# A change to a kernel

A Trainium2 kernel in Tile. Each change is traced through the code before it is run; then its result is given, and at the end why.

## The inputs

From the reference program:

~~~python
D_MODEL = 1024
BATCH = 1
SEQ = 1024
DEPTH = 1
MEM_LEN = 256
SSM_WIDTH = D_MODEL // 2
SSM_GROUP = 16
SSM_GROUPS = SSM_WIDTH // SSM_GROUP
SSM_STATE = 64
SSM_LOG_STEP_MIN = math.log(1e-3)
SSM_LOG_STEP_MAX = math.log(1e-1)
GLA_WIDTH = D_MODEL - SSM_WIDTH
GLA_HEADS = 4
GLA_DV = GLA_WIDTH // GLA_HEADS
GLA_DK = GLA_DV // 2
GLA_KEY_WIDTH = GLA_HEADS * GLA_DK
GLA_GATE_RANK = 16
GLA_TAU = 16.0
GLA_CHUNK = 16
MIX_WIDTH = SSM_WIDTH + GLA_WIDTH
IN_COLS = SSM_WIDTH + 2 * GLA_KEY_WIDTH + 2 * GLA_WIDTH + GLA_GATE_RANK
MEM_HEADS = 4
MEM_HEAD_DIM = D_MODEL // MEM_HEADS
D_FF = 4 * D_MODEL
DN_ALPHA = (2.0 * DEPTH) ** 0.25
DN_BETA = (8.0 * DEPTH) ** -0.25
LN_EPS = 1e-5
kernel_name = "hybrid_s5_gla_memxattn_deepnorm"
~~~

The reference program's inputs, by name, type and shape:

~~~text
x: float32 [1, 1024, 1024]
mem: float32 [1, 256, 1024]
emb_ln_g: float32 [1024]
emb_ln_b: float32 [1024]
mem_ln_g: float32 [1024]
mem_ln_b: float32 [1024]
w_in: float32 [1, 1024, 2064]
ssm_lam_re: float32 [1, 32, 64]
ssm_lam_im: float32 [1, 32, 64]
ssm_log_step: float32 [1, 32]
ssm_b_re: float32 [1, 32, 64, 16]
ssm_b_im: float32 [1, 32, 64, 16]
ssm_c_re: float32 [1, 32, 16, 64]
ssm_c_im: float32 [1, 32, 16, 64]
ssm_d: float32 [1, 32, 16]
w_glu: float32 [1, 512, 512]
b_glu: float32 [1, 512]
w_gate_up: float32 [1, 16, 256]
b_gate: float32 [1, 256]
gla_norm_g: float32 [1, 512]
w_out: float32 [1, 1024, 1024]
ln1_g: float32 [1, 1024]
ln1_b: float32 [1, 1024]
w_mq: float32 [1, 1024, 1024]
w_mkv: float32 [1, 1024, 2048]
w_mo: float32 [1, 1024, 1024]
ln2_g: float32 [1, 1024]
ln2_b: float32 [1, 1024]
w_ff1: float32 [1, 1024, 4096]
w_ff2: float32 [1, 4096, 1024]
ln3_g: float32 [1, 1024]
ln3_b: float32 [1, 1024]
~~~

## The kernel

This version passes the check below. Parts that the changes do not touch are left out, as marked.

~~~python
from contextlib import ExitStack
import concourse.bass as bass
import concourse.tile as tile
from concourse import mybir
from concourse._compat import with_exitstack
F32 = mybir.dt.float32
F32R = mybir.dt.float32r
I32 = mybir.dt.int32
U8 = mybir.dt.uint8
AF = mybir.ActivationFunctionType
ALU = mybir.AluOpType
AX = mybir.AxisListType
PSUM = bass.MemoryType.PSUM
DRAM = bass.MemoryType.DRAM
P = 128
D = 1024
SEQ = 1024
NT = SEQ // P
MEM = 256
NG = 32
NJ = NG // 2
SH = 16
T = 8
EPS = 1e-5
ALPHA = 2.0 ** 0.25
TAU = 16.0
LEVELS = (1, 2, 4, 8, 16, 32, 64)
MAGIC = 12582912.0
# ... lines 29 to 37 left out
):
    nc = tc.nc
    V = nc.vector
    A = nc.scalar
    G = nc.gpsimd
    PE = nc.tensor
    x, mem, out = x[0], mem[0], out[0]
    w_in, w_glu, w_gate_up, w_out = w_in[0], w_glu[0], w_gate_up[0], w_out[0]
    w_mq, w_mkv, w_mo, w_ff1, w_ff2 = w_mq[0], w_mkv[0], w_mo[0], w_ff1[0], w_ff2[0]
    dram = ctx.enter_context(tc.tile_pool(name="dram", bufs=1, space=DRAM))
    h0_d = dram.tile([SEQ, D], F32, name="h0_d")
    v_d = dram.tile([SEQ, 512], F32, name="v_d")
    sr_d = dram.tile([SEQ, 512], F32, name="sr_d")
    a_d = dram.tile([D, D], F32, name="a_d")
    vw_d = dram.tile([D, D], F32, name="vw_d")
    glr_d = dram.tile([32, SEQ], F32, name="glr_d")
    taps_d = dram.tile([NJ // 2, SH, 2, 2, 2 * P], F32, name="taps_d")
    const = ctx.enter_context(tc.tile_pool(name="const", bufs=1))
    small = ctx.enter_context(tc.tile_pool(name="small", bufs=4))
    rowp = ctx.enter_context(tc.tile_pool(name="rowp", bufs=1))
    rawp = ctx.enter_context(tc.tile_pool(name="rawp", bufs=4))
    wp = ctx.enter_context(tc.tile_pool(name="wp", bufs=5))
    arena = ctx.enter_context(tc.tile_pool(name="arena", bufs=9))
    stage = ctx.enter_context(tc.tile_pool(name="stage", bufs=2))
    psp = ctx.enter_context(tc.tile_pool(name="psp", bufs=2, space=PSUM))
    def slot(name, shape, dtype=F32):
        return arena.tile(shape, dtype, tag="s", name=name)
    def bank(tag="d", shape=(P, 512)):
        return psp.tile(list(shape), F32, tag=tag, bufs={"d": 3, "s": 3, "g": 2}[tag], name="ps_" + tag)
    def ts(e, o, i, s1, s2=None, op0=ALU.mult, op1=None):
        if s2 is None:
            e.tensor_scalar(out=o, in0=i, scalar1=s1, scalar2=None, op0=op0)
        else:
            e.tensor_scalar(out=o, in0=i, scalar1=s1, scalar2=s2, op0=op0, op1=op1)
    def tt(e, o, a, b, op):
        e.tensor_tensor(out=o, in0=a, in1=b, op=op)
    def stt(e, o, a, s, b, op0, op1):
        e.scalar_tensor_tensor(out=o, in0=a, scalar=s, in1=b, op0=op0, op1=op1)
    def act(o, i, f=AF.Copy, **kw):
        A.activation(out=o, in_=i, func=f, **kw)
    def split(hi, lo, src, scale=None, e=nc.vector):
        if scale is None:
            act(hi, src)
            tt(e, lo, src, hi.bitcast(F32), ALU.subtract)
        else:
            act(hi, src, scale=scale)
            stt(V, lo, src, scale, hi.bitcast(F32), ALU.mult, ALU.subtract)
    P3 = ((0, 0), (0, 1), (1, 0))
    def mm3(o, lhs, rhs, first, last):
        for n, (i, j) in enumerate(P3):
            PE.matmul(o, lhs(i), rhs(j), start=first and n == 0, stop=last and n == 2)
    def rsqrt(e, y, v, t):
        ts(e, y.bitcast(I32), v.bitcast(I32), -0.5, 1597463007.0, ALU.mult, ALU.add)
        for _ in range(3):
            stt(e, t, y, -0.5, y, ALU.mult, ALU.mult)
            tt(e, t, t, v, ALU.mult)
            stt(e, y, t, 1.5, y, ALU.add, ALU.mult)
    def rsqrt1(y, v, eps, t):
        vh, w = t[:, 0:1], t[:, 1:2]
        ts(V, vh, v, eps, -0.5, ALU.add, ALU.mult)
        ts(V, y.bitcast(I32), vh.bitcast(I32), -0.5, 1597463007.0 - 2.0 ** 30 - 2.0 ** 22, ALU.mult, ALU.add)
        for _ in range(3):
            stt(V, w, y, vh, y, ALU.mult, ALU.mult)
            stt(V, y, w, 1.5, y, ALU.add, ALU.mult)
    ident = const.tile([P, P], F32, name="ident")
    G.memset(ident, 0.0)
    G.affine_select(out=ident, in_=ident, compare_op=ALU.not_equal, fill=1.0, base=0,
                    pattern=[[-1, P]], channel_multiplier=1)
    def weight(src, shape, e=nc.vector):
        raw = rawp.tile(shape, F32, tag="raw", name="raw")
        nc.sync.dma_start(out=raw, in_=src)
        hl = wp.tile([P, 2] + list(shape[1:]), F32R, tag="w", name="hl")
        split(hl[:, 0], hl[:, 1], raw, e=e)
        return hl
    def wcols(src, k0, c0):
        return weight(src[k0 * P:(k0 + 2) * P, c0:c0 + 512].rearrange("(k p) n -> p k n", p=P), [P, 2, 512])
    def ln_rows(g, b):
        r = rowp.tile([P, 2, D], F32, tag="row", name="row")
        for i, v in enumerate((g, b)):
            if len(v.shape) == 1:
                v = v.rearrange("(o n) -> o n", o=1)
            nc.sync.dma_start(out=r[:, i, :], in_=v.to_broadcast([P, D]))
        return r
    def layer_norm(xt, rows):
        st = small.tile([P, 2, 6], F32, tag="st", name="st")
        mv = small.tile([P, 2], F32, tag="mv", name="mv")
        tq = small.tile([P, 3], F32, tag="tq", name="tq")
        for i in range(2):
            V.bn_stats(out=st[:, i, :], in_=xt[:, i * 512:(i + 1) * 512])
        V.bn_aggr(out=mv, in_=st)
        rsqrt1(tq[:, 0:1], mv[:, 1:2], EPS, tq[:, 1:3])
        stt(V, xt, xt, mv[:, 0:1], rows[:, 0, :], ALU.subtract, ALU.mult)
        lo_, hi_ = slice(0, 512), slice(512, D)
        stt(V, xt[:, lo_], xt[:, lo_], tq[:, 0:1], rows[:, 1, lo_], ALU.mult, ALU.add)
        act(xt[:, hi_], xt[:, hi_], scale=tq[:, 0:1])
        tt(G, xt[:, hi_], xt[:, hi_], rows[:, 1, hi_], ALU.add)
    def transposes(src_ap, dst):
        for b in range(2):
            pt = bank("s", (P, 4, P))
            for j in range(4):
                PE.transpose(pt[:, j, :], src_ap(4 * b + j), ident)
            hi, lo = dst(b)
            split(hi, lo, pt)
# ... lines 141 to 152 left out
    def h0(k, hl):
        return h0T[k // 4][hl][:, k % 4, :]
    def mem_proj(c0):
        ws = [weight(w_mkv[kk * 512:(kk + 1) * 512, c0:c0 + 256].rearrange("(k p) n -> p k n", p=P), [P, 4, 256], G)
              for kk in range(2)]
        ps = bank("d", (P, 2, MEM))
        for dk in range(2):
            for k in range(8):
                mm3(ps[:, dk, :], lambda i: ws[k // 4][:, i, k % 4, dk * P:(dk + 1) * P],
                    lambda j: mnT[:, j, k, :], k == 0, k == 7)
        o = stage.tile([P, 2, 2, MEM], F32R, tag="kv", bufs=1, name="kvT")
        split(o[:, 0], o[:, 1], ps)
        return o
    def mem_head(h, tag="d"):
        kT = mem_proj(h * 256)
        for ch in range(2):
            raw = rawp.tile([P, 4, 256], F32, tag="raw", name="wq")
            nc.sync.dma_start(out=raw, in_=w_mq[ch * 512:(ch + 1) * 512, h * 256:(h + 1) * 256]
                              .rearrange("(k p) n -> p k n", p=P))
            wq = wp.tile([P, 2, 2, 512], F32R, tag="w", name="wqT")
            for dk in range(2):
                ps = bank(tag, (P, 4, P))
                for ck in range(4):
                    PE.transpose(ps[:, ck, :], raw[:, ck, dk * P:(dk + 1) * P], ident)
                split(wq[:, 0, dk, :], wq[:, 1, dk, :], ps.rearrange("p a c -> p (a c)"))
            for c2 in range(2):
                ps = bank("d", (P, 2, MEM))
                for c in range(2):
                    ck = c2 * 2 + c
                    for dk in range(2):
                        mm3(ps[:, c, :], lambda i: wq[:, i, dk, ck * P:(ck + 1) * P],
                            lambda j: kT[:, j, dk, :], dk == 0, dk == 1)
                st = stage.tile([P, 2, MEM], F32, tag="rt", bufs=2, name="ast")
                act(st, ps)
                r0 = ch * 512 + c2 * 256
                nc.sync.dma_start(out=a_d[r0:r0 + 256, h * 256:(h + 1) * 256].rearrange("(c p) m -> p c m", p=P),
                                  in_=st)
        vT = mem_proj(D + h * 256)
        for n in range(2):
            wo = weight(w_mo[h * 256:(h + 1) * 256, n * 512:(n + 1) * 512].rearrange("(k p) n -> p k n", p=P),
                        [P, 2, 512], G)
            for mt in range(2):
                ps = bank()
                for dk in range(2):
                    mm3(ps, lambda i: vT[:, i, dk, mt * P:(mt + 1) * P], lambda j: wo[:, j, dk, :],
                        dk == 0, dk == 1)
                st = stage.tile([P, 512], F32, tag="rt", bufs=2, name="vst")
                act(st, ps)
                r0 = h * 256 + mt * P
                nc.sync.dma_start(out=vw_d[r0:r0 + P, n * 512:(n + 1) * 512], in_=st)
    mem_head(0, "g")
    def z_block(w, tok, t, epi):
        po = bank()
        for k in range(8):
            mm3(po, lambda i: tok(h0(k, i), t), lambda j: w[k // 2][:, j, k % 2, :], k == 0, k == 7)
        epi(t, po)
    def z_tm(w, tok, epi):
        for t in range(NT):
            z_block(w, tok, t, epi)
    def tok_block(ap, t):
        return ap[:, t * P:(t + 1) * P]
    def tok_stride(ap, t):
        return ap.rearrange("p (c t) -> p t c", t=T)[:, t, :]
    rows = ln_rows(emb_ln_g, emb_ln_b)
    wr = [wcols(w_in, 2 * kp, 1536) for kp in range(4)]
    xs = [slot("xs0", [P, 4, D])]
    h0T = [[slot(f"h0T{kh}{hl}", [P, 4, SEQ], F32R) for hl in range(2)] for kh in range(2)]
    U = slot("U", [P, NG, T, SH])
    ng = U.rearrange("p g t h -> p (g t h)")[:, 0:512]
    nc.sync.dma_start(out=ng, in_=gla_norm_g.to_broadcast([P, 512]))
    ts(G, ng, ng, 0.5)
    xs.append(slot("xs1", [P, 4, D]))
    def r_epi(t, po):
        th_ = stage.tile([P, 512], F32, tag="rt", bufs=2, name="rt")
        act(th_, po, AF.Tanh, scale=0.5)
        stt(V, th_, th_, 1.0, po, ALU.add, ALU.mult)
        tt(G, th_, th_, ng, ALU.mult)
        nc.sync.dma_start(out=sr_d[t * P:(t + 1) * P, :], in_=th_)
    def embed(tk):
        xt = xs[tk // 4][:, tk % 4, :]
        nc.sync.dma_start(out=xt, in_=x[tk * P:(tk + 1) * P, :])
        layer_norm(xt, rows)
        nc.sync.dma_start(out=h0_d[tk * P:(tk + 1) * P, :], in_=xt)
        transposes(lambda k: xt[:, k * P:(k + 1) * P],
                   lambda b: tuple(h0T[b][hl][:, :, tk * P:(tk + 1) * P] for hl in range(2)))
    for tk in range(NT):
        embed(tk)
        if tk:
            z_block(wr, tok_block, tk - 1, r_epi)
    z_block(wr, tok_block, NT - 1, r_epi)
    wu = [wcols(w_in, 2 * kp, 0) for kp in range(4)]
    z_tm(wu, tok_stride, lambda t, po: act(U[:, :, t, :], po.rearrange("c (g h) -> c g h", h=SH)))
    qk = slot("qk", [P, 4, SEQ])
    G.memset(qk[:, 0, 0:1], 0.0)
    mask = const.tile([P, 9, 64], U8, name="mask")
    prm_s = slot("prm", [P, 4096])
    mk = prm_s[:, 1792:1792 + 5 * P].rearrange("p (a t) -> p a t", a=5)
    ii, jj, xf, gt, ge = (mk[:, i, :] for i in range(5))
    ii, jj = ii.bitcast(I32), jj.bitcast(I32)
    G.iota(ii, pattern=[[1, P]], base=0, channel_multiplier=0)
    G.iota(jj, pattern=[[0, P]], base=0, channel_multiplier=1)
    tt(V, gt, ii, jj, ALU.is_gt)
    tt(V, ii, ii, jj, ALU.bitwise_xor)
    tt(V, xf, ii, gt, ALU.mult)
    def right(ap, s, two):
        return ap.rearrange("p (n w s) -> p n w s", w=2, s=s)[:, :, two, :]
    for li, s in enumerate(LEVELS):
        ts(V, ge, xf, float(s), op0=ALU.is_ge)
        stt(V, mask[:, li, :].rearrange("p (n s) -> p n s", s=s), right(xf, s, 1), float(2 * s),
            right(ge, s, 1), ALU.is_lt, ALU.mult)
    for two in range(2):
        V.tensor_copy(mask[:, 7 + two, :].rearrange("p (n s) -> p n s", s=1), right(ident, 1, two))
    par = rowp.tile([P, 2176], F32, tag="row", name="par")
    par_n = [0]
    def keep(*dims):
        n = 1
        for d in dims:
            n *= d
        o = par_n[0]
        par_n[0] += n
        names = "abcd"[:len(dims)]
        return par[:, o:o + n].rearrange("p (" + " ".join(names) + ") -> p " + " ".join(names),
                                         **dict(zip(names, dims)))
    scr = prm_s[:, 0:1024].rearrange("p (a j) -> p a j", j=NJ)
    scr_n = [0]
    def pt(n=1):
        i = scr_n[0]
        scr_n[0] += n
        return scr[:, i, :] if n == 1 else scr[:, i:i + n, :]
    e = V
    pm = stage.tile([P, P], F32, tag="cn", name="pm")
    lst = const.tile([P, 2], F32, name="lst")
# ... lines 285 to 288 left out
    G.tensor_copy(out=pm[64:80, :].rearrange("j (g p) -> j g p", g=2),
                  in_=lst[64:80, :].unsqueeze(2).to_broadcast([16, 2, 64]))
# ... lines 291 to 294 left out
    lr, li, ls = prm[:, 0, :], prm[:, 2, :], prm[:, 4, :]
    C2 = keep(2, NJ, SH)
    cps = bank("g", (P, 4, P))
    for ri, c in enumerate((ssm_c_re, ssm_c_im)):
        for jh in range(2):
            cn = stage.tile([P, P], F32, tag="cn", name="cn")
# ... lines 301 to 312 left out
    def exp_parts(z):
        zc, n, r, em, sc, kk = etmp
        ex, ex1 = pt(), pt()
        ts(e, zc, z, 88.0, -90.0, ALU.min, ALU.max)
        ts(e, n, zc, LOG2E, MAGIC, ALU.mult, ALU.add)
        ts(e, n, n, MAGIC, op0=ALU.subtract)
# ... lines 319 to 328 left out
        return ex, ex1
    def cmul(e, o_re, o_im, a_re, a_im, b_re, b_im, t):
        tt(e, o_re, a_re, b_re, ALU.mult)
        tt(e, t, a_im, b_im, ALU.mult)
        tt(e, o_re, o_re, t, ALU.subtract)
        tt(e, o_im, a_re, b_im, ALU.mult)
        tt(e, t, a_im, b_re, ALU.mult)
        tt(e, o_im, o_im, t, ALU.add)
# ... lines 337 to 343 left out
    ts(e, kk, kk, MAGIC, op0=ALU.subtract)
# ... lines 345 to 356 left out
    stt(e, sn, sn, 1.0, hh, ALU.add, ALU.mult)
    ts(e, cs, x2, 1.0 / f[16])
    for i, sg in ((14, -1), (12, 1), (10, -1), (8, 1), (6, -1), (4, 1), (2, -1)):
        stt(e, cs, cs, sg / f[i], x2, ALU.add, ALU.mult)
    ts(e, cs, cs, 1.0, op0=ALU.add)
    stt(e, cm1, sn, -2.0, sn, ALU.mult, ALU.mult)
    stt(e, sn, sn, 2.0, cs, ALU.mult, ALU.mult)
    ts(e, cs, cm1, 1.0, op0=ALU.add)
    e = G
    pw = keep(2, 9, NJ)
    tw = pt(4)
    G.memset(pw[:, 0, 0, :], 1.0)
# ... lines 369 to 401 left out
    nre, den, fre, fim = (pt() for _ in range(4))
# ... lines 403 to 414 left out
    tt(e, hh, nre, li, ALU.mult)
    tt(e, fim, fim, hh, ALU.subtract)
    tt(e, fim, fim, den, ALU.mult)
    Bb = keep(2, NJ, SH)
    b2 = prm_s[:, 1024:1792].rearrange("p (r j h) -> p r j h", r=3, j=NJ)
    for ri, b in enumerate((ssm_b_re, ssm_b_im)):
        nc.sync.dma_start(out=b2[:, ri], in_=b[0].rearrange("(j g) p h -> (g p) j h", g=2))
    cmul(e, Bb[:, 0], Bb[:, 1], b2[:, 0], b2[:, 1], fre.unsqueeze(2).to_broadcast([P, NJ, SH]),
         fim.unsqueeze(2).to_broadcast([P, NJ, SH]), b2[:, 2])
    NB = 2
    Ub = U.rearrange("c g t h -> c (g t h)").rearrange("c (b t f) -> c b t f", b=NJ // NB, t=T)
    class Batch:
        def __init__(self, bt):
            sa = slot("s5", [P, 4096])
            def region(o, pat, **kw):
                n = 1
                for v in kw.values():
                    n *= v
                return sa[:, o:o + n].rearrange(pat, **kw)
# ... lines 434 to 447 left out
        uT, Mt, Wt, wtmp, Sz, rot, rs, Vt, tmp, tmp9, Bz = (getattr(s, n_) for n_ in
            ('uT', 'Mt', 'Wt', 'wtmp', 'Sz', 'rot', 'rs', 'Vt', 'tmp', 'tmp9', 'Bz'))
# ... lines 450 to 498 left out
        uT, Mt, Wt, wtmp, Sz, rot, rs, Vt, tmp, tmp9, Bz = (getattr(s, n_) for n_ in
            ('uT', 'Mt', 'Wt', 'wtmp', 'Sz', 'rot', 'rs', 'Vt', 'tmp', 'tmp9', 'Bz'))
# ... lines 501 to 542 left out
        act(gl1, gl1, AF.Tanh, scale=0.7978845608028654)
        uo = Ub[:, bt].rearrange("c t (g h) -> c g t h", h=SH)
        ts(V, gl1, gl1, 1.0, op0=ALU.add)
# ... lines 546 to 555 left out
        for th in range(2):
# ... lines 557 to 561 left out
    wg_raw = stage.tile([P, 8, 16], F32, tag="cn", name="wg_raw")
    nc.sync.dma_start(out=wg_raw, in_=w_in[:, 2048:2064].rearrange("(k p) n -> p k n", p=P))
    wg = wp.tile([P, 8, 32], F32R, tag="w", name="wg")
    split(wg[:, :, 0:16], wg[:, :, 16:32], wg_raw)
    for th in range(2):
        po = bank()
# ... lines 568 to 571 left out
        gst = stage.tile([32, 512], F32, tag="rt", bufs=2, name="gst")
# ... lines 573 to 575 left out
    def v_epi(t, po):
        vs = stage.tile([P, 512], F32, tag="rt", bufs=2, name="vs")
        act(vs, po)
        nc.sync.dma_start(out=v_d[t * P:(t + 1) * P, :], in_=vs)
    z_tm(wv, tok_block, v_epi)
    g1 = slot("g1", [P, 4096])
    g2 = slot("g2", [P, 4096])
    g3 = slot("g3", [P, 4096])
    Y = [None, slot("Y1", [P, 4, SEQ])]
    Pc = g1[:, 0:2048].rearrange("p (a t) -> p a t", a=2)
    glr, wup = g2[:, 0:SEQ], g2[:, SEQ:SEQ + 256]
    bgate = const.tile([P, 2], F32, name="bgate")
    nc.sync.dma_start(out=bgate, in_=b_gate.rearrange("o (t p) -> p (o t)", p=P))
    G.memset(g2[:, 0:SEQ + 256], 0.0)
    nc.sync.dma_start(out=glr[0:32, :], in_=glr_d)
    for r in range(2):
        nc.sync.dma_start(out=wup[16 * r:16 * r + 16, :], in_=w_gate_up)
    for a in range(2):
        for th in range(2):
            po = bank()
            PE.matmul(po, wup[:, a * P:(a + 1) * P], glr[:, th * 512:(th + 1) * 512], start=True, stop=True)
            t1 = g1[:, 2048 + a * 1024 + th * 512:][:, 0:512]
            act(t1, po, AF.Abs, bias=bgate[:, a:a + 1])
            act(t1, t1, AF.Exp, scale=-1.0)
            ts(V, Pc[:, a, th * 512:(th + 1) * 512], po, bgate[:, a:a + 1], 0.0, ALU.add, ALU.min)
    for a in range(2):
        t1 = g1[:, 2048 + a * 1024:][:, 0:1024]
        act(t1, t1, AF.Ln, bias=1.0)
        tt(V, Pc[:, a, :], Pc[:, a, :], t1, ALU.subtract)
    y1f = Y[1].rearrange("p k t -> p (k t)")
    rw = rowp.tile([P, 2048], F32, tag="row", name="rw")
    def half(ap, *dims):
        return ap.rearrange("p (a t) -> p a t", a=2)
    EX = [[half(z) for z in (g1[:, 2048:3072], g3[:, 0:1024])], [half(y1f[:, z:z + 1024]) for z in (0, 1024)]]
    XR = [[z.rearrange("p (a h t) -> p a h t", a=2, h=2) for z in zs]
          for zs in ((g2[:, 0:1024], g2[:, 1024:2048]), (y1f[:, 2048:3072], y1f[:, 3072:4096]))]
    Rc = [half(z) for z in (g1[:, 3072:4096], rw[:, 0:1024])]
    Am = [z.rearrange("p (c h t) -> p c h t", c=4, h=4) for z in (g2[:, 2048:4096], g3[:, 2048:4096])]
    Sz = g3[:, 1024:1536].rearrange("p (a h v) -> p a h v", a=2, h=2)
    ktm_ = [g3[:, z:z + 256] for z in (1536, 1792)]
    on_ = [rw[:, z:z + 512] for z in (1024, 1536)]
    G.memset(g2[:, 0:2048], 0.0)
    G.memset(y1f[:, 2048:4096], 0.0)
    for hb in range(2):
        G.memset(Rc[hb], 0.0)
        G.memset(Am[hb], 0.0)
    G.memset(Sz, 0.0)
    nx = [0, 0]
    def pick(ap, s, two):
        return ap.rearrange("p a (n w s) -> p a n w s", w=2, s=s)[:, :, :, two, :]
    def parts(hb):
        t0 = hb * 512
        return qk[:, 0:2, t0:t0 + 512], qk[:, 2:4, t0:t0 + 512], Pc[:, :, t0:t0 + 512], Rc[hb]
    def scores(hb, stat, xr, mi, s, two):
        for cp in range(2):
            ps = bank("g", (P, 2, 4, 64))
            for c in range(2):
                cc = 2 * cp + c
                for a in range(2):
                    PE.matmul(ps[:, c, 2 * a:2 * a + 2, :], stat[:, a, cc * P:(cc + 1) * P],
                              xr[:, a, :, cc * 64:(cc + 1) * 64], start=True, stop=True)
            o = Am[hb][:, 2 * cp:2 * cp + 2].rearrange("p c h (n w s) -> p (c h) n w s", w=2, s=s)[:, :, :, two, :]
            m = mask[:, mi, :].rearrange("p (n s) -> p n s", s=s).unsqueeze(1).to_broadcast([P, 8, 64 // s, s])
            V.copy_predicated(o, m, ps.rearrange("p c h (n s) -> p (c h) n s", s=s))
    def diagonal(hb, two):
        q, k, pc, rc = parts(hb)
        xr = XR[hb][nx[hb] % 2]
        nx[hb] += 1
        for h in range(2):
            pr_ = slice(64 * h, 64 * h + 64)
            act(xr[pr_, :, h, :], pick(q[pr_], 1, two)[:, :, :, 0])
        scores(hb, k, xr, 7 + two, 1, two)
    def level(hb, li, s):
        q, k, pc, rc = parts(hb)
        xr, ex = XR[hb][nx[hb] % 2], EX[hb][nx[hb] % 2]
        nx[hb] += 1
        act(pick(ex, s, 1), pick(pc, s, 1), AF.Exp, scale=1.0 / TAU)
        for h in range(2):
            pr_ = slice(64 * h, 64 * h + 64)
            tt(V, xr[pr_, :, h, :].rearrange("p a (n s) -> p a n s", s=s), pick(q[pr_], s, 1),
               pick(ex[pr_], s, 1), ALU.mult)
        if s > 1:
            act(pick(ex, s, 0), pick(rc, s, 0), AF.Exp, scale=1.0 / TAU)
            tt(G, pick(ex, s, 0), pick(ex, s, 0), pick(k, s, 0), ALU.mult)
        scores(hb, ex if s > 1 else k, xr, li, s, 1)
        last = [pick(pc, s, w)[:, :, :, s - 1:s].to_broadcast([P, 2, 256 // s, s]) for w in range(2)]
        tt(G, pick(rc, s, 0), pick(rc, s, 0), last[1], ALU.add)
        tt(G, pick(pc, s, 1), pick(pc, s, 1), last[0], ALU.add)
    dec = [small.tile([P, 2, 4], F32, tag="dec", name="dec") for hb in range(2)]
    def finish(hb):
        q, k, pc, rc = parts(hb)
        act(pc, pc, AF.Exp, scale=1.0 / TAU)
        V.tensor_copy(dec[hb], pc.rearrange("p a (c t) -> p a c t", c=4)[:, :, :, P - 1])
        tt(V, pc, pc, q, ALU.mult)
        act(rc, rc, AF.Exp, scale=1.0 / TAU)
        tt(G, rc, rc, k, ALU.mult)
    for two in range(2):
        for hb in range(2):
            diagonal(hb, two)
    for li, s in enumerate(LEVELS):
        for hb in range(2):
            level(hb, li, s)
    for hb in range(2):
        finish(hb)
    glu = slot("glu", [P, 4096])
    glu_s = glu[:, 0:2048].bitcast(F32R).rearrange("p (b i k c) -> p b i k c", b=2, i=2, k=4)
    v_ = [glu[:, z:z + 512] for z in (2048, 2560)]
    sr_ = [glu[:, z:z + 512] for z in (3072, 3584)]
    Y[0] = slot("Y0", [P, 4, SEQ])
    wgl = [wcols(w_glu, 2 * kp, 0) for kp in range(2)]
    bglu = const.tile([P, 512], F32, name="bglu")
    nc.sync.dma_start(out=bglu, in_=b_glu.to_broadcast([P, 512]))
    def glu_in(t):
        gps = bank("s", (P, 4, P))
        for k in range(8):
            if k % 2 == 0:
                PE.transpose(gps[0:64, k // 2, :], Ub[:, k, t, :], ident)
            else:
                PE.matmul(gps[64:128, k // 2, :], Ub[:, k, t, :], ident, start=True, stop=True)
        gT = glu_s[:, t % 2]
        split(gT[:, 0], gT[:, 1], gps)
        po = bank()
        for k in range(4):
            mm3(po, lambda i: gT[:, i, k, :], lambda j: wgl[k // 2][:, j, k % 2, :], k == 0, k == 3)
        sg = stage.tile([P, 512], F32, tag="rt", bufs=2, name="sg")
        stt(V, sg, po, 0.5, bglu, ALU.mult, ALU.add)
        act(sg, sg, AF.Tanh, scale=0.5)
        sg8 = sg.rearrange("c (b f) -> c b f", b=8)
        stt(V, sg8, sg8, 1.0, Ub[:, :, t, :], ALU.add, ALU.mult)
        return sg
    def glu_out(t, sg):
        yp = bank("s", (P, 4, P))
        for k in range(4):
            PE.transpose(yp[:, k, :], sg[:, k * P:(k + 1) * P], ident)
        act(Y[0].rearrange("p k (c t) -> p k c t", t=T)[:, :, :, t], yp, scale=0.25)
    pend = []
    for t in range(T):
        pend.append((t, glu_in(t)))
        if len(pend) > 1:
            glu_out(*pend.pop(0))
    for z in pend:
        glu_out(*z)
    def gla_chunk(tk):
        hb, c = tk // 4, tk % 4
        q, k, qs, ks = parts(hb)
        cs_ = slice(c * P, (c + 1) * P)
        ktm, on, sr, vt = ktm_[tk % 2], on_[tk % 2], sr_[tk % 2], v_[tk % 2]
        nc.sync.dma_start(out=vt, in_=v_d[tk * P:(tk + 1) * P, :])
        nc.sync.dma_start(out=sr, in_=sr_d[tk * P:(tk + 1) * P, :])
        if tk < NT - 1:
            kp_ = bank("s", (P, 2, P))
            for a in range(2):
                PE.transpose(kp_[:, a, :], ks[:, a, cs_], ident)
            act(ktm.rearrange("p (a d) -> p a d", a=2), kp_)
        po = bank("s", (P, 4, P))
        for a in range(2):
            if tk:
                PE.matmul(po[:, 2 * a:2 * a + 2, :], qs[:, a, cs_], Sz[:, a], start=True, stop=False)
            for h in (2 * a, 2 * a + 1):
                PE.matmul(po[:, h, :], Am[hb][:, c, h, :], vt[:, h * P:(h + 1) * P],
                          start=tk == 0, stop=tk == 0 or h % 2 == 1)
        if tk < NT - 1:
            up = bank("s", (P, 2, 2, P))
            for a in range(2):
                PE.matmul(up[:, a], ktm[:, a * P:(a + 1) * P], vt[:, a * 256:(a + 1) * 256], start=True, stop=True)
            for a in range(2):
                for h in range(2):
                    pr_ = slice(64 * h, 64 * h + 64)
                    stt(V, Sz[pr_, a, h, :], Sz[pr_, a, h, :], dec[hb][pr_, a, c:c + 1], up[pr_, a, h, :],
                        ALU.mult, ALU.add)
        sq = small.tile([P, 12], F32, tag="sq", name="sq")
        for h in range(4):
            act(on[:, h * P:(h + 1) * P], po[:, h, :], AF.Square, accum_out=sq[:, h:h + 1])
        ts(V, sq[:, 0:4], sq[:, 0:4], 1.0 / P, EPS, ALU.mult, ALU.add)
        rsqrt(V, sq[:, 4:8], sq[:, 0:4], sq[:, 8:12])
        on4 = on.rearrange("p (h v) -> p h v", h=4)
        tt(V, on4, po, sq[:, 4:8].unsqueeze(2).to_broadcast([P, 4, P]), ALU.mult)
        tt(G, on, on, sr, ALU.mult)
        return tk, on
    def gla_out(tk, on):
        yp = bank("s", (P, 4, P))
        for h in range(4):
            PE.transpose(yp[:, h, :], on[:, h * P:(h + 1) * P], ident)
        act(Y[1][:, :, tk * P:(tk + 1) * P], yp)
    pend = []
    for tk in range(NT):
        pend.append(gla_chunk(tk))
        if len(pend) > 1:
            gla_out(*pend.pop(0))
    for z in pend:
        gla_out(*z)
    for h in range(1, 4):
        mem_head(h)
    def new_act(name):
        return [[slot(f"{name}{kh}{th}", [P, 2, 4, 512], F32R) for th in range(2)] for kh in range(2)]
    class Act:
        def __init__(self, name):
            self.t, self.name = {}, name
        def __call__(self, kh, th):
            if (kh, th) not in self.t:
                self.t[kh, th] = slot(f"{self.name}{kh}{th}", [P, 2, 4, 512], F32R)
            return self.t[kh, th]
        def lhs(self, k, i, t):
            return self(k // 4, t // 4)[:, i, k % 4, (t % 4) * P:(t % 4 + 1) * P]
        def rhs(self, k, j, th):
            return self(k // 4, th)[:, j, k % 4, :]
        def dst(self, t):
            return lambda b: tuple(self(b, t // 4)[:, hl, :, (t % 4) * P:(t % 4 + 1) * P] for hl in range(2))
    def dense(a, wsrc, epi):
        late = None
        for n in range(2):
            w = [wcols(wsrc, 2 * kp, n * 512) for kp in range(4)]
            for t in range(NT):
                po = bank()
                for k in range(8):
                    mm3(po, lambda i: a.lhs(k, i, t), lambda j: w[k // 2][:, j, k % 2, :], k == 0, k == 7)
                if late:
                    late()
                late = epi(n, t, po)
        if late:
            late()
    ya = Act("y")
    for kh in range(2):
        for th in range(2):
            for c in range(2):
                o = ya(kh, th)
                split(o[:, 0, 2 * c:2 * c + 2, :], o[:, 1, 2 * c:2 * c + 2, :],
                      Y[kh][:, 2 * c:2 * c + 2, th * 512:(th + 1) * 512])
    R = [slot(f"R{th}", [P, 4, D]) for th in range(2)]
    def res(t):
        return R[t // 4][:, t % 4, :]
    for t in range(NT):
        nc.sync.dma_start(out=res(t), in_=h0_d[t * P:(t + 1) * P, :])
    def post_norm(nxt, rows):
        def epi(n, t, po):
            r = res(t)[:, n * 512:(n + 1) * 512]
            stt(V, r, r, ALPHA, po, ALU.mult, ALU.add)
            if n == 1:
                layer_norm(res(t), rows)
                return lambda: transposes(lambda k: res(t)[:, k * P:(k + 1) * P], nxt.dst(t))
        return epi
    h1 = Act("h1")
    dense(ya, w_out, post_norm(h1, ln_rows(ln1_g, ln1_b)))
    pa = Act("p")
    def softmax_epi(n, t, po):
        sm = small.tile([P, 3, 2], F32, tag="sm", name="sm")
        V.reduce_max(out=sm[:, 0, :], in_=po.rearrange("p (h m) -> p h m", h=2), axis=AX.X)
        ts(V, sm[:, 0, :], sm[:, 0, :], -1.0 / 16.0)
        pr_ = stage.tile([P, 2, MEM], F32, tag="rt", bufs=2, name="prob")
        for h in range(2):
            act(pr_[:, h, :], po[:, h * MEM:(h + 1) * MEM], AF.Exp, scale=1.0 / 16.0, bias=sm[:, 0, h:h + 1],
                accum_out=sm[:, 1, h:h + 1])
        V.reciprocal(sm[:, 2, :], sm[:, 1, :])
        tt(V, pr_, pr_, sm[:, 2, :].unsqueeze(2).to_broadcast([P, 2, MEM]), ALU.mult)
        def late():
            pt_ = bank("s", (P, 4, P))
            for b in range(4):
                PE.transpose(pt_[:, b, :], pr_[:, b // 2, (b % 2) * P:(b % 2 + 1) * P], ident)
            hi, lo = pa.dst(t)(n)
            split(hi, lo, pt_)
        return late
    dense(h1, a_d, softmax_epi)
    h2 = Act("h2")
    dense(pa, vw_d, post_norm(h2, ln_rows(ln2_g, ln2_b)))
    rows3 = ln_rows(ln3_g, ln3_b)
    NGRP = 16
    def up(g):
        gT = slot("gT", [P, 2, 2, SEQ], F32R)
        w1 = [weight(w_ff1[:, fc * P:(fc + 1) * P].rearrange("(k p) n -> p k n", p=P), [P, 8, P])
              for fc in (2 * g, 2 * g + 1)]
        for th in range(2):
            for f_ in range(2):
                po = bank()
                for k in range(8):
                    mm3(po, lambda i: w1[f_][:, i, k, :], lambda j: h2.rhs(k, j, th), k == 0, k == 7)
                rl = stage.tile([P, 512], F32, tag="rt", bufs=2, name="rl")
                act(rl, po, AF.Relu)
                tt(G, rl, rl, rl, ALU.mult)
                split(gT[:, f_, 0, th * 512:(th + 1) * 512], gT[:, f_, 1, th * 512:(th + 1) * 512], rl)
        return gT
# ... lines 856 to 877 left out
_INS = ['x', 'mem', 'emb_ln_g', 'emb_ln_b', 'mem_ln_g', 'mem_ln_b', 'w_in', 'ssm_lam_re', 'ssm_lam_im',
# ... lines 879 to 881 left out
_OUTS = [((1, 1024, 1024), 'float32')]
def kernel(**inputs):
# ... lines 884 to 890 left out
    for name in _INS:
# ... lines 892 to 895 left out
        args.append(nc.dram_tensor(f"in_{name}_dram", a.shape, _mybir.dt.from_np(a.dtype), kind="ExternalInput").ap())
    for i, (shape, dtype) in enumerate(_OUTS):
        dt = _mybir.dt.from_np(_np.dtype(dtype))
        args.append(nc.dram_tensor(f"out_{i}_dram", shape, dt, kind="ExternalOutput").ap())
# ... lines 900 to 905 left out
~~~

## The check

Each version is built for the chip and then run in the instruction-level simulator with its race detector on. The run must end, and the outputs must be finite and agree with the reference within bounds. A version can fail by a data race, a semaphore race, a deadlock, NaN or inf, wrong values, a read of memory that it has not written, or a refusal by the build. The simulator fills memory that was never written with NaN and refuses most reads of bytes that still belong to an earlier tile. Tile gives a tile its slot at its first write; tiles of one tag take their slots in the order in which the code first writes them, while other ready work may be reordered; a deadlock over slots is found when the kernel is built.

## Change 1, to the kernel above

~~~diff
--- before.py
+++ after.py
@@ -163,7 +163,7 @@
         o = stage.tile([P, 2, 2, MEM], F32R, tag="kv", bufs=1, name="kvT")
         split(o[:, 0], o[:, 1], ps)
         return o
-    def mem_head(h, tag="d"):
+    def mem_k(h, tag="d"):
         kT = mem_proj(h * 256)
         for ch in range(2):
             raw = rawp.tile([P, 4, 256], F32, tag="raw", name="wq")
@@ -187,6 +187,7 @@
                 r0 = ch * 512 + c2 * 256
                 nc.sync.dma_start(out=a_d[r0:r0 + 256, h * 256:(h + 1) * 256].rearrange("(c p) m -> p c m", p=P),
                                   in_=st)
+    def mem_v(h):
         vT = mem_proj(D + h * 256)
         for n in range(2):
             wo = weight(w_mo[h * 256:(h + 1) * 256, n * 512:(n + 1) * 512].rearrange("(k p) n -> p k n", p=P),
@@ -200,7 +201,6 @@
                 act(st, ps)
                 r0 = h * 256 + mt * P
                 nc.sync.dma_start(out=vw_d[r0:r0 + P, n * 512:(n + 1) * 512], in_=st)
-    mem_head(0, "g")
     def z_block(w, tok, t, epi):
         po = bank()
         for k in range(8):
@@ -213,15 +213,23 @@
         return ap[:, t * P:(t + 1) * P]
     def tok_stride(ap, t):
         return ap.rearrange("p (c t) -> p t c", t=T)[:, t, :]
+    def load_x(th):
+        for i in range(4):
+            tk = th * 4 + i
+            nc.sync.dma_start(out=xs[th][:, i, :], in_=x[tk * P:(tk + 1) * P, :])
+    mem_k(0, "g")
+    xs = [slot("xs0", [P, 4, D])]
+    load_x(0)
     rows = ln_rows(emb_ln_g, emb_ln_b)
-    wr = [wcols(w_in, 2 * kp, 1536) for kp in range(4)]
-    xs = [slot("xs0", [P, 4, D])]
     h0T = [[slot(f"h0T{kh}{hl}", [P, 4, SEQ], F32R) for hl in range(2)] for kh in range(2)]
     U = slot("U", [P, NG, T, SH])
     ng = U.rearrange("p g t h -> p (g t h)")[:, 0:512]
     nc.sync.dma_start(out=ng, in_=gla_norm_g.to_broadcast([P, 512]))
     ts(G, ng, ng, 0.5)
     xs.append(slot("xs1", [P, 4, D]))
+    load_x(1)
+    mem_v(0)
+    wr = [wcols(w_in, 2 * kp, 1536) for kp in range(4)]
     def r_epi(t, po):
         th_ = stage.tile([P, 512], F32, tag="rt", bufs=2, name="rt")
         act(th_, po, AF.Tanh, scale=0.5)
@@ -230,7 +238,6 @@
         nc.sync.dma_start(out=sr_d[t * P:(t + 1) * P, :], in_=th_)
     def embed(tk):
         xt = xs[tk // 4][:, tk % 4, :]
-        nc.sync.dma_start(out=xt, in_=x[tk * P:(tk + 1) * P, :])
         layer_norm(xt, rows)
         nc.sync.dma_start(out=h0_d[tk * P:(tk + 1) * P, :], in_=xt)
         transposes(lambda k: xt[:, k * P:(k + 1) * P],
@@ -240,11 +247,7 @@
         if tk:
             z_block(wr, tok_block, tk - 1, r_epi)
     z_block(wr, tok_block, NT - 1, r_epi)
-    wu = [wcols(w_in, 2 * kp, 0) for kp in range(4)]
-    z_tm(wu, tok_stride, lambda t, po: act(U[:, :, t, :], po.rearrange("c (g h) -> c g h", h=SH)))
-    qk = slot("qk", [P, 4, SEQ])
-    G.memset(qk[:, 0, 0:1], 0.0)
-    mask = const.tile([P, 9, 64], U8, name="mask")
+    mask = const.tile([P, 7, 64], U8, name="mask")
     prm_s = slot("prm", [P, 4096])
     mk = prm_s[:, 1792:1792 + 5 * P].rearrange("p (a t) -> p a t", a=5)
     ii, jj, xf, gt, ge = (mk[:, i, :] for i in range(5))
@@ -256,12 +259,11 @@
     tt(V, xf, ii, gt, ALU.mult)
     def right(ap, s, two):
         return ap.rearrange("p (n w s) -> p n w s", w=2, s=s)[:, :, two, :]
-    for li, s in enumerate(LEVELS):
+    V.tensor_copy(mask[:, 0:2, :].rearrange("p a t -> p (a t)"), ident)
+    for li, s in enumerate(LEVELS[:5]):
         ts(V, ge, xf, float(s), op0=ALU.is_ge)
-        stt(V, mask[:, li, :].rearrange("p (n s) -> p n s", s=s), right(xf, s, 1), float(2 * s),
+        stt(V, mask[:, 2 + li, :].rearrange("p (n s) -> p n s", s=s), right(xf, s, 1), float(2 * s),
             right(ge, s, 1), ALU.is_lt, ALU.mult)
-    for two in range(2):
-        V.tensor_copy(mask[:, 7 + two, :].rearrange("p (n s) -> p n s", s=1), right(ident, 1, two))
     par = rowp.tile([P, 2176], F32, tag="row", name="par")
     par_n = [0]
     def keep(*dims):
@@ -362,7 +364,6 @@
     stt(e, cm1, sn, -2.0, sn, ALU.mult, ALU.mult)
     stt(e, sn, sn, 2.0, cs, ALU.mult, ALU.mult)
     ts(e, cs, cm1, 1.0, op0=ALU.add)
-    e = G
     pw = keep(2, 9, NJ)
     tw = pt(4)
     G.memset(pw[:, 0, 0, :], 1.0)
@@ -419,8 +420,12 @@
     b2 = prm_s[:, 1024:1792].rearrange("p (r j h) -> p r j h", r=3, j=NJ)
     for ri, b in enumerate((ssm_b_re, ssm_b_im)):
         nc.sync.dma_start(out=b2[:, ri], in_=b[0].rearrange("(j g) p h -> (g p) j h", g=2))
-    cmul(e, Bb[:, 0], Bb[:, 1], b2[:, 0], b2[:, 1], fre.unsqueeze(2).to_broadcast([P, NJ, SH]),
+    cmul(G, Bb[:, 0], Bb[:, 1], b2[:, 0], b2[:, 1], fre.unsqueeze(2).to_broadcast([P, NJ, SH]),
          fim.unsqueeze(2).to_broadcast([P, NJ, SH]), b2[:, 2])
+    wu = [wcols(w_in, 2 * kp, 0) for kp in range(4)]
+    z_tm(wu, tok_stride, lambda t, po: act(U[:, :, t, :], po.rearrange("c (g h) -> c g h", h=SH)))
+    qk = slot("qk", [P, 4, SEQ])
+    G.memset(qk[:, 0, 0:1], 0.0)
     NB = 2
     Ub = U.rearrange("c g t h -> c (g t h)").rearrange("c (b t f) -> c b t f", b=NJ // NB, t=T)
     class Batch:
@@ -581,8 +586,12 @@
     g1 = slot("g1", [P, 4096])
     g2 = slot("g2", [P, 4096])
     g3 = slot("g3", [P, 4096])
-    Y = [None, slot("Y1", [P, 4, SEQ])]
-    Pc = g1[:, 0:2048].rearrange("p (a t) -> p a t", a=2)
+    dc, o = {}, 0
+    for s in LEVELS + (P,):
+        w = 2 * SEQ // s
+        dc[s] = g1[:, o:o + w].rearrange("p (a t) -> p a t", a=2)
+        o += w
+    dc_all = g1[:, 0:o]
     glr, wup = g2[:, 0:SEQ], g2[:, SEQ:SEQ + 256]
     bgate = const.tile([P, 2], F32, name="bgate")
     nc.sync.dma_start(out=bgate, in_=b_gate.rearrange("o (t p) -> p (o t)", p=P))
@@ -594,94 +603,82 @@
         for th in range(2):
             po = bank()
             PE.matmul(po, wup[:, a * P:(a + 1) * P], glr[:, th * 512:(th + 1) * 512], start=True, stop=True)
-            t1 = g1[:, 2048 + a * 1024 + th * 512:][:, 0:512]
+            t1 = g3[:, a * 1024 + th * 512:][:, 0:512]
             act(t1, po, AF.Abs, bias=bgate[:, a:a + 1])
             act(t1, t1, AF.Exp, scale=-1.0)
-            ts(V, Pc[:, a, th * 512:(th + 1) * 512], po, bgate[:, a:a + 1], 0.0, ALU.add, ALU.min)
+            ts(V, dc[1][:, a, th * 512:(th + 1) * 512], po, bgate[:, a:a + 1], 0.0, ALU.add, ALU.min)
     for a in range(2):
-        t1 = g1[:, 2048 + a * 1024:][:, 0:1024]
+        t1 = g3[:, a * 1024:][:, 0:1024]
         act(t1, t1, AF.Ln, bias=1.0)
-        tt(V, Pc[:, a, :], Pc[:, a, :], t1, ALU.subtract)
-    y1f = Y[1].rearrange("p k t -> p (k t)")
+        tt(V, dc[1][:, a, :], dc[1][:, a, :], t1, ALU.subtract)
+    for s in LEVELS:
+        pair = dc[s].rearrange("p a (n w) -> p a n w", w=2)
+        tt(V, dc[2 * s], pair[:, :, :, 0], pair[:, :, :, 1], ALU.add)
+    act(dc_all, dc_all, AF.Exp, scale=1.0 / TAU)
     rw = rowp.tile([P, 2048], F32, tag="row", name="rw")
-    def half(ap, *dims):
-        return ap.rearrange("p (a t) -> p a t", a=2)
-    EX = [[half(z) for z in (g1[:, 2048:3072], g3[:, 0:1024])], [half(y1f[:, z:z + 1024]) for z in (0, 1024)]]
-    XR = [[z.rearrange("p (a h t) -> p a h t", a=2, h=2) for z in zs]
-          for zs in ((g2[:, 0:1024], g2[:, 1024:2048]), (y1f[:, 2048:3072], y1f[:, 3072:4096]))]
-    Rc = [half(z) for z in (g1[:, 3072:4096], rw[:, 0:1024])]
-    Am = [z.rearrange("p (c h t) -> p c h t", c=4, h=4) for z in (g2[:, 2048:4096], g3[:, 2048:4096])]
-    Sz = g3[:, 1024:1536].rearrange("p (a h v) -> p a h v", a=2, h=2)
-    ktm_ = [g3[:, z:z + 256] for z in (1536, 1792)]
-    on_ = [rw[:, z:z + 512] for z in (1024, 1536)]
-    G.memset(g2[:, 0:2048], 0.0)
-    G.memset(y1f[:, 2048:4096], 0.0)
+    Q = g2.rearrange("p (a h t) -> p a h t", a=2, h=2)
+    K = qk[:, 2:4, :]
+    Am = g3.rearrange("p (c h t) -> p c h t", c=8, h=4)
+    S = rw[:, 0:256].rearrange("p (a v) -> p a v", a=2)
+    ktm_ = [rw[:, z:z + 256] for z in (256, 512)]
+    on_ = [rw[:, z:z + 512] for z in (768, 1280)]
+    for h in range(2):
+        G.memset(Q[64 - 64 * h:128 - 64 * h, :, h, :], 0.0)
     for hb in range(2):
-        G.memset(Rc[hb], 0.0)
-        G.memset(Am[hb], 0.0)
-    G.memset(Sz, 0.0)
-    nx = [0, 0]
+        G.memset(Am[:, 4 * hb:4 * hb + 4], 0.0)
+    G.memset(S, 0.0)
+    hrow = [slice(0, 64), slice(64, 128)]
     def pick(ap, s, two):
         return ap.rearrange("p a (n w s) -> p a n w s", w=2, s=s)[:, :, :, two, :]
-    def parts(hb):
-        t0 = hb * 512
-        return qk[:, 0:2, t0:t0 + 512], qk[:, 2:4, t0:t0 + 512], Pc[:, :, t0:t0 + 512], Rc[hb]
-    def scores(hb, stat, xr, mi, s, two):
-        for cp in range(2):
+    def scores(c, s, po):
+        for a in range(2):
+            xr = Q[:, a, :, c * P:(c + 1) * P]
+            if s:
+                xr = xr.rearrange("p h (n w s) -> p h n w s", w=2, s=s)[:, :, :, 1, :]
+            PE.matmul(po[:, 2 * a:2 * a + 2], K[:, a, c * P:(c + 1) * P], xr, start=True, stop=True)
+    def diagonal(hb):
+        tb = slice(hb * 512, hb * 512 + 512)
+        for h in range(2):
+            act(Q[hrow[h], :, h, tb], qk[hrow[h], 0:2, tb])
+        for c in range(4 * hb, 4 * hb + 4):
+            po = bank("g", (P, 4, P))
+            scores(c, 0, po)
+            V.copy_predicated(Am[:, c], mask[:, 0:2].rearrange("p a t -> p (a t)").unsqueeze(1)
+                              .to_broadcast([P, 4, P]), po)
+        for h in range(2):
+            tt((V, G)[h], Q[hrow[h], :, h, tb], Q[hrow[h], :, h, tb], dc[1][hrow[h], :, tb], ALU.mult)
+    def level(hb, li, s):
+        for cp in range(2 * hb, 2 * hb + 2):
             ps = bank("g", (P, 2, 4, 64))
             for c in range(2):
-                cc = 2 * cp + c
-                for a in range(2):
-                    PE.matmul(ps[:, c, 2 * a:2 * a + 2, :], stat[:, a, cc * P:(cc + 1) * P],
-                              xr[:, a, :, cc * 64:(cc + 1) * 64], start=True, stop=True)
-            o = Am[hb][:, 2 * cp:2 * cp + 2].rearrange("p c h (n w s) -> p (c h) n w s", w=2, s=s)[:, :, :, two, :]
-            m = mask[:, mi, :].rearrange("p (n s) -> p n s", s=s).unsqueeze(1).to_broadcast([P, 8, 64 // s, s])
-            V.copy_predicated(o, m, ps.rearrange("p c h (n s) -> p (c h) n s", s=s))
-    def diagonal(hb, two):
-        q, k, pc, rc = parts(hb)
-        xr = XR[hb][nx[hb] % 2]
-        nx[hb] += 1
+                scores(2 * cp + c, s, ps[:, c])
+            o = Am[:, 2 * cp:2 * cp + 2].rearrange("p c h (n w s) -> p (c h) n w s", w=2, s=s)[:, :, :, 1, :]
+            i = ps.rearrange("p c h (n s) -> p (c h) n s", s=s)
+            if s < 32:
+                m = mask[:, 2 + li, :].rearrange("p (n s) -> p n s", s=s).unsqueeze(1).to_broadcast([P, 8, 64 // s, s])
+                V.copy_predicated(o, m, i)
+            else:
+                for n in range(64 // s):
+                    rows_ = slice(2 * s * n, 2 * s * n + s)
+                    act(o[rows_, :, n, :], i[rows_, :, n, :])
+        tb = slice(hb * 512, hb * 512 + 512)
+        nb = 256 // s
+        d = [pick(dc[s][:, :, hb * 2 * nb:(hb + 1) * 2 * nb], 1, w)[:, :, :, 0] for w in range(2)]
         for h in range(2):
-            pr_ = slice(64 * h, 64 * h + 64)
-            act(xr[pr_, :, h, :], pick(q[pr_], 1, two)[:, :, :, 0])
-        scores(hb, k, xr, 7 + two, 1, two)
-    def level(hb, li, s):
-        q, k, pc, rc = parts(hb)
-        xr, ex = XR[hb][nx[hb] % 2], EX[hb][nx[hb] % 2]
-        nx[hb] += 1
-        act(pick(ex, s, 1), pick(pc, s, 1), AF.Exp, scale=1.0 / TAU)
-        for h in range(2):
-            pr_ = slice(64 * h, 64 * h + 64)
-            tt(V, xr[pr_, :, h, :].rearrange("p a (n s) -> p a n s", s=s), pick(q[pr_], s, 1),
-               pick(ex[pr_], s, 1), ALU.mult)
-        if s > 1:
-            act(pick(ex, s, 0), pick(rc, s, 0), AF.Exp, scale=1.0 / TAU)
-            tt(G, pick(ex, s, 0), pick(ex, s, 0), pick(k, s, 0), ALU.mult)
-        scores(hb, ex if s > 1 else k, xr, li, s, 1)
-        last = [pick(pc, s, w)[:, :, :, s - 1:s].to_broadcast([P, 2, 256 // s, s]) for w in range(2)]
-        tt(G, pick(rc, s, 0), pick(rc, s, 0), last[1], ALU.add)
-        tt(G, pick(pc, s, 1), pick(pc, s, 1), last[0], ALU.add)
-    dec = [small.tile([P, 2, 4], F32, tag="dec", name="dec") for hb in range(2)]
-    def finish(hb):
-        q, k, pc, rc = parts(hb)
-        act(pc, pc, AF.Exp, scale=1.0 / TAU)
-        V.tensor_copy(dec[hb], pc.rearrange("p a (c t) -> p a c t", c=4)[:, :, :, P - 1])
-        tt(V, pc, pc, q, ALU.mult)
-        act(rc, rc, AF.Exp, scale=1.0 / TAU)
-        tt(G, rc, rc, k, ALU.mult)
-    for two in range(2):
-        for hb in range(2):
-            diagonal(hb, two)
+            q = pick(Q[hrow[h], :, h, tb], s, 1)
+            tt((V, G)[h], q, q, d[0][hrow[h]].unsqueeze(3).to_broadcast([64, 2, nb, s]), ALU.mult)
+        k = pick(K[:, :, tb], s, 0)
+        tt(G, k, k, d[1].unsqueeze(3).to_broadcast([P, 2, nb, s]), ALU.mult)
+    for hb in range(2):
+        diagonal(hb)
     for li, s in enumerate(LEVELS):
         for hb in range(2):
             level(hb, li, s)
-    for hb in range(2):
-        finish(hb)
     glu = slot("glu", [P, 4096])
     glu_s = glu[:, 0:2048].bitcast(F32R).rearrange("p (b i k c) -> p b i k c", b=2, i=2, k=4)
     v_ = [glu[:, z:z + 512] for z in (2048, 2560)]
     sr_ = [glu[:, z:z + 512] for z in (3072, 3584)]
-    Y[0] = slot("Y0", [P, 4, SEQ])
+    Y = [slot(f"Y{i}", [P, 4, SEQ]) for i in range(2)]
     wgl = [wcols(w_glu, 2 * kp, 0) for kp in range(2)]
     bglu = const.tile([P, 512], F32, name="bglu")
     nc.sync.dma_start(out=bglu, in_=b_glu.to_broadcast([P, 512]))
@@ -708,6 +705,7 @@
         for k in range(4):
             PE.transpose(yp[:, k, :], sg[:, k * P:(k + 1) * P], ident)
         act(Y[0].rearrange("p k (c t) -> p k c t", t=T)[:, :, :, t], yp, scale=0.25)
+    mem_k(1)
     pend = []
     for t in range(T):
         pend.append((t, glu_in(t)))
@@ -715,34 +713,30 @@
             glu_out(*pend.pop(0))
     for z in pend:
         glu_out(*z)
+    mem_v(1)
+    mem_k(2)
+    mem_v(2)
     def gla_chunk(tk):
-        hb, c = tk // 4, tk % 4
-        q, k, qs, ks = parts(hb)
-        cs_ = slice(c * P, (c + 1) * P)
         ktm, on, sr, vt = ktm_[tk % 2], on_[tk % 2], sr_[tk % 2], v_[tk % 2]
         nc.sync.dma_start(out=vt, in_=v_d[tk * P:(tk + 1) * P, :])
         nc.sync.dma_start(out=sr, in_=sr_d[tk * P:(tk + 1) * P, :])
         if tk < NT - 1:
             kp_ = bank("s", (P, 2, P))
             for a in range(2):
-                PE.transpose(kp_[:, a, :], ks[:, a, cs_], ident)
+                PE.transpose(kp_[:, a, :], K[:, a, tk * P:(tk + 1) * P], ident)
             act(ktm.rearrange("p (a d) -> p a d", a=2), kp_)
         po = bank("s", (P, 4, P))
-        for a in range(2):
+        for h in range(4):
             if tk:
-                PE.matmul(po[:, 2 * a:2 * a + 2, :], qs[:, a, cs_], Sz[:, a], start=True, stop=False)
-            for h in (2 * a, 2 * a + 1):
-                PE.matmul(po[:, h, :], Am[hb][:, c, h, :], vt[:, h * P:(h + 1) * P],
-                          start=tk == 0, stop=tk == 0 or h % 2 == 1)
+                PE.matmul(po[:, h, :], Q[:, h // 2, h % 2, tk * P:(tk + 1) * P], S[:, h // 2, :], start=True, stop=False)
+            PE.matmul(po[:, h, :], Am[:, tk, h, :], vt[:, h * P:(h + 1) * P], start=tk == 0, stop=True)
         if tk < NT - 1:
             up = bank("s", (P, 2, 2, P))
             for a in range(2):
                 PE.matmul(up[:, a], ktm[:, a * P:(a + 1) * P], vt[:, a * 256:(a + 1) * 256], start=True, stop=True)
-            for a in range(2):
-                for h in range(2):
-                    pr_ = slice(64 * h, 64 * h + 64)
-                    stt(V, Sz[pr_, a, h, :], Sz[pr_, a, h, :], dec[hb][pr_, a, c:c + 1], up[pr_, a, h, :],
-                        ALU.mult, ALU.add)
+            tt(G, S, S, dc[P][:, :, tk:tk + 1].to_broadcast([P, 2, P]), ALU.mult)
+            for h in range(2):
+                tt(V, S[hrow[h]], S[hrow[h]], up[hrow[h], :, h, :], ALU.add)
         sq = small.tile([P, 12], F32, tag="sq", name="sq")
         for h in range(4):
             act(on[:, h * P:(h + 1) * P], po[:, h, :], AF.Square, accum_out=sq[:, h:h + 1])
@@ -764,8 +758,8 @@
             gla_out(*pend.pop(0))
     for z in pend:
         gla_out(*z)
-    for h in range(1, 4):
-        mem_head(h)
+    mem_k(3)
+    mem_v(3)
     def new_act(name):
         return [[slot(f"{name}{kh}{th}", [P, 2, 4, 512], F32R) for th in range(2)] for kh in range(2)]
     class Act:
@@ -781,19 +775,19 @@
             return self(k // 4, th)[:, j, k % 4, :]
         def dst(self, t):
             return lambda b: tuple(self(b, t // 4)[:, hl, :, (t % 4) * P:(t % 4 + 1) * P] for hl in range(2))
-    def dense(a, wsrc, epi):
-        late = None
+    late = []
+    def flush(keep=0):
+        while len(late) > keep:
+            late.pop(0)()
+    def dense(a, wsrc, epi, lag):
         for n in range(2):
             w = [wcols(wsrc, 2 * kp, n * 512) for kp in range(4)]
             for t in range(NT):
                 po = bank()
                 for k in range(8):
                     mm3(po, lambda i: a.lhs(k, i, t), lambda j: w[k // 2][:, j, k % 2, :], k == 0, k == 7)
-                if late:
-                    late()
-                late = epi(n, t, po)
-        if late:
-            late()
+                flush(lag - 1)
+                epi(n, t, po)
     ya = Act("y")
     for kh in range(2):
         for th in range(2):
@@ -812,10 +806,10 @@
             stt(V, r, r, ALPHA, po, ALU.mult, ALU.add)
             if n == 1:
                 layer_norm(res(t), rows)
-                return lambda: transposes(lambda k: res(t)[:, k * P:(k + 1) * P], nxt.dst(t))
+                late.append(lambda: transposes(lambda k: res(t)[:, k * P:(k + 1) * P], nxt.dst(t)))
         return epi
     h1 = Act("h1")
-    dense(ya, w_out, post_norm(h1, ln_rows(ln1_g, ln1_b)))
+    dense(ya, w_out, post_norm(h1, ln_rows(ln1_g, ln1_b)), 2)
     pa = Act("p")
     def softmax_epi(n, t, po):
         sm = small.tile([P, 3, 2], F32, tag="sm", name="sm")
@@ -827,16 +821,16 @@
                 accum_out=sm[:, 1, h:h + 1])
         V.reciprocal(sm[:, 2, :], sm[:, 1, :])
         tt(V, pr_, pr_, sm[:, 2, :].unsqueeze(2).to_broadcast([P, 2, MEM]), ALU.mult)
-        def late():
+        def tail():
             pt_ = bank("s", (P, 4, P))
             for b in range(4):
                 PE.transpose(pt_[:, b, :], pr_[:, b // 2, (b % 2) * P:(b % 2 + 1) * P], ident)
             hi, lo = pa.dst(t)(n)
             split(hi, lo, pt_)
-        return late
-    dense(h1, a_d, softmax_epi)
+        late.append(tail)
+    dense(h1, a_d, softmax_epi, 2)
     h2 = Act("h2")
-    dense(pa, vw_d, post_norm(h2, ln_rows(ln2_g, ln2_b)))
+    dense(pa, vw_d, post_norm(h2, ln_rows(ln2_g, ln2_b)), 2)
     rows3 = ln_rows(ln3_g, ln3_b)
     NGRP = 16
     def up(g):
@@ -844,6 +838,8 @@
         w1 = [weight(w_ff1[:, fc * P:(fc + 1) * P].rearrange("(k p) n -> p k n", p=P), [P, 8, P])
               for fc in (2 * g, 2 * g + 1)]
         for th in range(2):
+            if th:
+                flush()
             for f_ in range(2):
                 po = bank()
                 for k in range(8):
~~~

### Trace

1. Hunks in order.
- `mem_head` splits into `mem_k` and `mem_v`; tags "kv" (1 buf), "raw", "w", "rt".
- `load_x` is hoisted; `wr` moves after `mem_v(0)`.
- `wu`, `z_tm` and `qk` move after `Bb`; `mask` becomes [P, 7, 64]; `prm_s` is now first written before `qk`.
- `e = G` is removed; `cmul` for `Bb` names G.
- `dc[s]` in `g1`; `t1` in `g3`; `Q` in `g2`, `K` in `qk`, `Am` in `g3`, `S`, `ktm_`, `on_` in `rw`.
- `scores`, `diagonal`, `level` are rewritten; both `Y` slots come after `glu`.
- `mem_k(1)` precedes the GLU loop; other heads move.
- `gla_chunk` uses one group per head; `S` is updated in place.
- `dense` uses a global `late` list with `lag` 2; `up` flushes at `th` 1.

2. Arena slots at the start, `bufs=9`. First writes after `mnT`, which `mem_proj` reads until the last head: xs0, U, xs1, four h0T, then prm: 9 with `mnT`. `qk` makes 10, which waits for an xs tile to be released, or 8 once both xs tiles are released. Tag "row": `par` waits for `rows`, whose last reader is `layer_norm` in `embed(7)`, written earlier. Tag "w", 5 slots: `mem_v(0)` runs two `ws` and two `wo`, whose matmuls depend on nothing later, then four `wr`. All fit.

3. Removal of `e = G`: the ops under `e` move to VectorE, with all operands in SBUF. Lines 369 to 414 are left out and not guessed.

4. `dc` sizes: 2048+1024+512+256+128+64+32+16 = 4080, within 4096. `dc[1]` is written by `ts` and `tt` before the pair sums, and each `dc[2*s]` is written from `dc[s]`. `rw` ends at 1280+512 = 1792 of 2048. `Q` is written by the memset on the other head's partitions and by `act` on `hrow[h]`; `Am` is zeroed after `t1` is consumed.

5. Decay algebra: after `diagonal`, q_t carries exp(g_t). At level s the right-half q holds the prefix product in its block and the left-half k the suffix product without its own term; the updates with `d[0]` and `d[1]` extend both to 2s. The state step uses `dc[P][:, :, tk:tk + 1]`; `dc[P]` has shape [P, 2, 8]. This matches the old scheme.

6. PSUM groups in `gla_chunk`: for each h the `start=True` matmul is followed at once by its accumulating matmul. The Trainium skill, PSUM — Partial Sum Buffer, states that a first matmul clears bits and not data, so finished heads survive. The s = 32 copies start at partitions 0 and 64 with 32 rows; s = 64 covers 0 to 63; these start on quadrant boundaries. The moving operand `xr` has three free dims and 128 elements against a [2, 64] output; lines 434 to 561 would not settle its encoding and the Trainium skill does not say.

7. Does `mem_k(1)` before the GLU loop starve tag "w"? Live: two `wgl`, read by `glu_in` later on TensorE. `mem_proj` takes two `ws` (4), `wqT` for ch 0 is the fifth, `wqT` for ch 1 needs a `ws`, released after `mem_proj`'s matmuls, which precede it. The slot is there. Arena at that point: U, qk, g1, g2, g3, glu, Y0, Y1 is 8.

8. Tag "rt" under `lag` 2 in the softmax dense: at block t, `flush(1)` leaves tail t-1 pending and runs tail t-2, then `epi` writes `pr_` t. Two tiles live, `bufs=2`; the slot of t-2 is freed by its tail, written just before. It fits.

9. Does the `late` list survive across dense calls correctly? `dense` no longer flushes at its end. Run `dense(ya, w_out, ...)`, n = 1: t=0 appends [0]; t=1 `flush(1)` pops none, list [0,1]; t=2 pops 0; and so on; t=7 pops 5, appends, list [6,7]. In `dense(h1, a_d, ...)`, n=0, t=0: matmuls read `h1` th 0, written by tails 0 to 3; `flush(1)` runs tail 6, softmax appends; t=1 runs tail 7. The matmuls for t=6 and 7 come later. For `pa`, the pending n=1 tails 6 and 7 run at t=0 and t=1 of the next dense: at t=0 list [6,7] pops 6; n=0 appends nothing, list [7]. At t=1 `flush(1)` has `len(late) > keep` false, since 1 > 1 fails. Tail 7 stays.

10. Follow `dense(pa, vw_d, post_norm(h2, ...), 2)`. `post_norm`'s `epi` appends only `if n == 1`. During n=0, t=1 to 7, the list is [softmax tail n=1, t=7] and is never popped. At n=0, t=7 the matmuls read `a.lhs(k, i, 7)` for k 0 to 7. For k 4 to 7 this is `pa(1, 1)[:, i, k % 4, 384:512]`. Its writer is `hi, lo = pa.dst(t)(n)` with t=7, n=1, inside the pending tail. That tail is traced only at n=1, t=1, after n=1, t=0 appends a second entry. By then n=0, t=7 has been traced, and Tile orders the later write after this read. So the n=0, t=7 read comes before any write of those columns under the name `p11`; tails 4 to 6 wrote only columns 0:384. The same question for `h1`: step 9 shows the softmax `epi` appends for n=0 too, so tail 7 leaves at t=1.

11. What do those bytes hold? `p11` takes an arena slot. Nine slots have been cycled many times by full 16 KiB tiles (xs, h0T, g1 to g3, Y, ya), so the bytes belong to an earlier tile. The simulator refuses such a read rather than yielding NaN.

12. Does a slot deadlock stop the build earlier? The pending tail holds one "rt" tile `prob`; the third dense writes no "rt" tile before it is popped, and `rl` comes after. Arena during the first dense: ya 4, R 2, with Y0 and Y1 released after the splits; h1 th 0 takes two, 8; h1 th 1 first written by tail 4 at t=6: `h1(0,1)` is the ninth, `h1(1,1)` needs a ya slot; ya th 0 was last read at t=3. It is free. Second dense: R 2, h1 4, `p00`, `p01` 8, `p10` at n=1 is 9, `p11` at n=1, t=6 takes an h1 th 0 slot, released after n=1, t=3. Third dense follows the first pattern. No cycle appears in the printed lines; `s5_main` and `down` are partly left out.

13. In `up(0)`: th 0 reads `h2` th 0, complete; `flush()` at th 1 runs tails 6 and 7 before the th 1 matmuls. Sound.

14. Weighing: the GLA rewrite, slots and banks close. The certain fault, on every schedule, is the read of `p11` columns 384:512 at n=0, t=7 of the third dense, left unwritten because `flush(lag - 1)` keeps one entry. Those bytes still belong to an h1 tile, so the run is expected to stop on a stale read; a refusal by the build of a new operand shape is the lesser possibility.

Verdict before the run: it reads memory that it has not written, or goes out of bounds (chance of passing: 3 in 100).

### Result

The version read memory that it had not written, or went out of bounds.

~~~text
RuntimeError: Attempt to read data for sbuf tensor p11_5965 (id: 348) accessed memory that's potentially conflicting with
  - h100_4996 (line 64, id: 279)
~~~

## Trying a fix

Steps 9 to 11 found this fault. The reader's tensor `p11_5965` (id 348) is `pa(1, 1)`; the earlier owner `h100_4996` (line 64, id 279) is `h1(0, 0)`. The repair must trace the carried tail 7 before block 7, while leaving the overlap across `dense` calls.

~~~diff
--- before.py
+++ after.py
@@ -787,5 +787,5 @@
                 for k in range(8):
                     mm3(po, lambda i: a.lhs(k, i, t), lambda j: w[k // 2][:, j, k % 2, :], k == 0, k == 7)
-                flush(lag - 1)
+                flush(0 if (n, t) == (0, 1) else lag - 1)
                 epi(n, t, po)
     ya = Act("y")
~~~

The third `dense` now writes tail 7 at n=0, t=1, six blocks before its first reader. In the second `dense` the same line also runs softmax tail 0 one block early; its probabilities are already written, and a "rt" slot is freed sooner. Arena demand stays at nine with h1 th 0 slots released as before. Wrong values hidden by the early stop, likely only in the rewritten GLA or left-out lines, remain the risk, a small one since the decay algebra closes. Chance of passing: 90 in 100.

The patched version passed the check.

The run confirms that tracing the carried tail before block 7 removes the stale read and that nothing hidden behind it fails; the patched version was not run on a chip. The patch cures the fault: `flush(0 if (n, t) == (0, 1) else lag - 1)` moves the write ahead of its reader. It gives up one block of lag for softmax tail 0 and keeps the overlap across calls. The printed lines show no second place to mend.

## Why change 1 failed

Steps 9 to 11 and the try have the fault right. The rule comes from the code and the message: a read traced before the write meant to feed it gets what the slot held before. A queue trimmed by length, once down to the length kept, moves only when it grows, and `post_norm` appends nothing at n=0. Before the change, the closing `if late: late()` in `dense` emptied it.

By the code a chip would be harmed too (not run): stale `h1` values stand in for probabilities in the last 128 tokens.

The trace in hindsight. Steps 9 and 10 decided it, and their account of the pending tail holds, except for one clause of step 9. That clause says that the n=1 tails 6 and 7 of `pa` run at t=0 and t=1 of the next `dense`. It is false for tail 7, as the end of the same step shows. The message bears out step 12's claim that `p11` takes an h1 th 0 slot. It also shows that the build accepted `xr`, which step 6 left open, and found no slot cycle. The patched version's pass adds that the outputs agree, so step 5's decay algebra stands with them.

Step 7's arena count of 8 at `mem_k(1)` is false: a tile gets its slot at its first write, and `glu`, `Y0` and `Y1` are first written later, in `glu_in`, `glu_out` and `gla_out`, so five of the eight named tiles hold a slot there. The overcount did not affect the verdict.

To carry over. When a deferred-work queue outlives its loop and is drained by length, run the length by hand through the next loop, including trips whose epilogue appends nothing, and check that each pending write is traced before its first reader.
